# A change to a kernel

A Trainium2 kernel in raw Bass. Each change is traced through the code before it is run; then its result is given, and at the end why.

## The inputs

From the reference program:

~~~python
D_MODEL = 1024
BATCH = 1
SEQ = 512
DEPTH = 1
RET_HEADS = 4
RET_DK = 64
RET_DV = 128
RET_CHUNK = 128
NSA_HEADS = 8
NSA_GROUPS = 2
NSA_HPG = NSA_HEADS // NSA_GROUPS
NSA_DH = 64
CMP_LEN = 32
CMP_STRIDE = 16
CMP_HIDDEN = 128
SLC_LEN = 64
SLC_TOPK = 16
WIN = 512
NSA_QB = 64
D_FF = ((8 * D_MODEL + 3 * 256 - 1) // (3 * 256)) * 256
ROPE_THETA = 10000.0
EPS = 1e-6
NEG = -1e30
FORCE = 1e6
IN_SIZES = (RET_HEADS * RET_DK, RET_HEADS * RET_DK, RET_HEADS * RET_DV, RET_HEADS * RET_DV,
            NSA_HEADS * NSA_DH,
            NSA_GROUPS * NSA_DH, NSA_GROUPS * NSA_DH,
            NSA_GROUPS * NSA_DH, NSA_GROUPS * NSA_DH,
            NSA_GROUPS * NSA_DH, NSA_GROUPS * NSA_DH,
            3 * NSA_HEADS)
IN_COLS = sum(IN_SIZES)
IN_SPLITS = tuple(int(v) for v in np.cumsum(IN_SIZES)[:-1])
MIX_WIDTH = RET_HEADS * RET_DV + NSA_HEADS * NSA_DH
kernel_name = 'hybrid_retention_nsa_block'
_drawn_inputs = setup_inputs
def setup_inputs(seed: int = 0) -> dict:
    key = jax.random.key(seed)
    k = jax.random.split(key, 20)
    def nrm(kk, shape, s):
        return jax.random.normal(kk, shape, jnp.float32) * s
    L, D, DH = DEPTH, D_MODEL, NSA_DH
    return {
        'x': nrm(k[0], (BATCH, SEQ, D), 1.0),
        'c': nrm(k[1], (BATCH, D), 1.0),
        'ln_mix_g': 1.0 + nrm(k[2], (L, D), 0.02),
        'ln_ffn_g': 1.0 + nrm(k[3], (L, D), 0.02),
        'w_ada': nrm(k[4], (L, D, 6 * D), 0.5 * D ** -0.5),
        'b_ada': nrm(k[5], (L, 6 * D), 0.01),
        'w_in': nrm(k[6], (L, D, IN_COLS), D ** -0.5),
        'cmp_pe_k': nrm(k[7], (L, CMP_LEN, DH), 0.02),
        'cmp_w1_k': nrm(k[8], (L, CMP_LEN * DH, CMP_HIDDEN), (CMP_LEN * DH) ** -0.5),
        'cmp_w2_k': nrm(k[9], (L, CMP_HIDDEN, DH), CMP_HIDDEN ** -0.5),
        'cmp_pe_v': nrm(k[10], (L, CMP_LEN, DH), 0.02),
        'cmp_w1_v': nrm(k[11], (L, CMP_LEN * DH, CMP_HIDDEN), (CMP_LEN * DH) ** -0.5),
        'cmp_w2_v': nrm(k[12], (L, CMP_HIDDEN, DH), CMP_HIDDEN ** -0.5),
        'w_out': nrm(k[13], (L, MIX_WIDTH, D), MIX_WIDTH ** -0.5),
        'w_ff_gate': nrm(k[14], (L, D, D_FF), D ** -0.5),
        'w_ff_up': nrm(k[15], (L, D, D_FF), D ** -0.5),
        'w_ff_down': nrm(k[16], (L, D_FF, D), D_FF ** -0.5),
        'ln_final_g': 1.0 + nrm(k[17], (D,), 0.02),
    }
def setup_inputs(seed=0):
    import zlib
    import numpy as np
    out = dict(_drawn_inputs(seed))
    spreads = {}
    factors = {'ln_mix_g': 8.0,
     'ln_ffn_g': 8.0,
     'b_ada': 5.059,
     'cmp_pe_k': 8.0,
     'cmp_w1_k': 4.308,
     'cmp_w2_k': 4.128,
     'cmp_pe_v': 51.091,
     'ln_final_g': 8.009}
    for name, (base, spread) in spreads.items():
        noise = np.random.default_rng([zlib.crc32(name.encode()), seed]).standard_normal(out[name].shape)
        drawn = base * np.exp(spread * noise) if base else spread * noise
        out[name] = jnp.asarray(drawn.astype(out[name].dtype))
    for name, factor in factors.items():
        out[name] = (out[name] * factor).astype(out[name].dtype)
    return out
~~~

## The kernel

This version passes the check below. Parts that the changes do not touch are left out, as marked.

~~~python
from contextlib import ExitStack
import numpy as np
import concourse.bass as bass
from concourse import mybir
F32 = mybir.dt.float32
F32R = mybir.dt.float32r
ALU = mybir.AluOpType
ACT = mybir.ActivationFunctionType
AX = mybir.AxisListType
P = 128
T, D, DFF = 512, 1024, 2816
TT, KT, FT = T // P, D // P, DFF // P
RH, RDK, RDV = 4, 64, 128
NH, NG, HPG, DH = 8, 2, 4, 64
CL, CS, CHID = 32, 16, 128
NC = T // CS - CL // CS + 1
CP = 32
# ... lines 18 to 31 left out
U_IN, U_OUT, U_GU, U_DOWN = UPC * len(CHUNKS), KT, 2 * FT, FT
U0_OUT = U_IN
U0_GU = U0_OUT + U_OUT
U0_DOWN = U0_GU + U_GU
UNITS = U0_DOWN + U_DOWN
OUT_TAIL = KT // 2
DOWN_TAIL = 3
# ... lines 39 to 60 stand in the diff
ADA_START = 16
ADA_UNITS = 13
ADA_LAST = 5 * KT
ADA_FFN = U0_GU + 8
ADA_OPS = 2 * ADA_START
K_ID, K_MASK, K_ROPE, K_CMASK, K_VALID, K_CROPE = 0, 128, 256, 768, 896, 900
# ... lines 67 to 69 left out
def chunk_of(u):
    return (u % 2, u // 2) if u < 2 * UPC else divmod(u, UPC)
# ... lines 72 to 87 left out
def block_kernel(nc, x, c, ln_mix_g, ln_ffn_g, w_ada, b_ada, w_in, cmp_pe_k, cmp_w1_k, cmp_w2_k,
# ... lines 89 to 102 left out
    with ExitStack() as ctx:
        KB = 1024
        BASE = 16512
        def at(name, shape, dt, kb):
            return nc.alloc_sbuf_tensor_at(name, shape, dt, offset=BASE + int(kb * KB))
        small_at = [112 * KB + 4160]
        def small(name, shape, dt=F32):
            kb = small_at[0] / KB
            small_at[0] += (4 * int(np.prod(shape[1:])) + 31) // 32 * 32
            return at(name, shape, dt, kb)
# ... lines 113 to 124 left out
        R = 122
        xT = at("xT", [P, KT, T], F32, R)
        early = at("early", [P, EARLY, D], F32, R + 16)
        xs = at("xs", [P, TT, D], F32, R + 54)
        hf = at("hf", [P, 2, T], F32, R + 70)
        junk = at("junk", [P, D], F32, R + 74)
        QTh = at("QTh", [P, HPG, T], F32R, R)
# ... lines 132 to 138 stand in the diff
        rv = at("rv", [P, TT, RH * RDV], F32, R + 36.125)
        rg = at("rg", [P, TT, RH * RDV], F32, R + 44.125)
        stage = at("stage", [P, TT, 512], F32, R + 54)
        rot = at("rot", [P, TT, 512], F32, R + 62)
        rt = at("rt", [P, 2, 512], F32, R + 70)
        twice = at("twice", [P, TT, 2 * NG, 2, DH], F32, R + 74)
        PT = at("PT", [P, 2, NG, T], F32, R + 54)
        MB = at("MB", [P, 2, HPG, P], F32R, R + 62)
        mix = at("mix", [P, 2, D], F32, R + 66)
        decay = at("decay", [P, RH, T], F32, R + 74)
        hTf = at("hTf", [P, 2, KT, T], F32, 0)
        masks = at("masks", [P, T], F32, R + 82)
        sc = at("sc", [P, NH, CP], F32, 104)
        pc = at("pc", [P, NH, CP], F32, 105)
        pcT = at("pcT", [P, NG, P], F32, 106)
# ... lines 154 to 159 stand in the diff
        act = at("act", [P, FT, T], F32, R + 16)
        ah = at("ah", [P, SPLIT, T], F32R, R + 60)
        al = at("al", [P, SPLIT, T], F32R, R + 68)
        xb = at("xb", [P, 2, D], F32, R + 76)
        sg = at("sg", [P, 2, T], F32, R + 76)
        h2 = at("h2", [P, 2, 4, P], F32, 108)
        BD = small("BD", [P, NG, HPG * DH])
        w2 = small("w2", [P, 2, DH])
        identR = small("identR", [P, P], F32R)
        maskR = small("maskR", [P, P], F32R)
        KCh = small("KCh", [P, NG, CP], F32R)
        KCl = small("KCl", [P, NG, CP], F32R)
        rows = at("rows", [P, P], F32, 108)
        cols = small("cols", [P, 88])
        cs = small("cs", [P, KT])
        mods = small("mods", [P, 4, KT])
        crow = at("crow", [KT, P], F32, R + 53.25)
        ones = at("ones", [P, P], F32, R + 52.125)
        onesR = at("onesR", [P, P], F32R, R + 53.25)
        ssq = small("ssq", [P, TT])
        part = small("part", [P, 3])
# ... lines 181 to 187 stand in the diff
        pbias = small("pbias", [P, 2])
        assert small_at[0] <= 122 * KB, small_at[0] / KB
        kcr = at("kcr", [CP, P], F32, R + 52.625)
        ident = cst[:, K_ID:K_ID + P]
        def ats(i, p):
# ... lines 193 to 198 stand in the diff
        def sem(name):
            return ctx.enter_context(nc.semaphore(name))
        raw_in = [sem(f"raw_in{i}") for i in range(RAW)]
        early_in = [sem(f"early_in{i}") for i in range(EARLY)]
        rows_in, biases_in, ident_in, const_in, w1_in, w2_in = sem("rows_in"), sem("biases_in"), sem("ident_in"), sem("const_in"), sem("w1_in"), sem("w2_in")
        bias1_in, bias2_in = sem("bias1_in"), sem("bias2_in")
        gfin_in, decay_in = sem("gfin_in"), sem("decay_in")
        x_in = [sem(f"x_in{t}") for t in range(TT)]
        xagain_in = sem("xagain_in")
        out_done = [sem(f"out_done{t}") for t in range(TT)]
        w_hi, w_lo, w_lo2, unit_used, ada_used = sem("w_hi"), sem("w_lo"), sem("w_lo2"), sem("unit_used"), sem("ada_used")
        ones_set, rowsT, cols_ok, c_silu, mod_sum, mod_read = (sem(n) for n in ("ones_set", "rowsT", "cols_ok", "c_silu", "mod_sum", "mod_read"))
        w_scaled = sem("w_scaled")
        h2b_ok, sqv_done = sem("h2b_ok"), sem("sqv_done")
        h_full = sem("h_full")
        sq_done, xn_done, xT_ps, xT_ok, h_hi, h_lo = (sem(n) for n in ("sq_done", "xn_done", "xT_ps", "xT_ok", "h_hi", "h_lo"))
        proj_ev, roped, rotT, rot_hi, rot_lo = (sem(n) for n in ("proj_ev", "roped", "rotT", "rot_hi", "rot_lo"))
        pe_cols, pairs_ps, pairs_ok, mlp1, mlp1_bias, mlp1_silu, mlp2, kc_rot, bd_ok, kcT, kcT_hi, kcT_lo = (
            sem(n) for n in ("pe_cols", "pairs_ps", "pairs_ok", "mlp1", "mlp1_bias", "mlp1_silu", "mlp2", "kc_rot", "bd_ok", "kcT", "kcT_hi", "kcT_lo"))
        rg_ok = sem("rg_ok")
# ... lines 219 to 225 stand in the diff
        o_ps, x1_ok, sq2, xb_ok, xbT, h2_ok, h2_hi, h2_lo = (sem(n) for n in ("o_ps", "x1_ok", "sq2", "xb_ok", "xbT", "h2_ok", "h2_hi", "h2_lo"))
        gate_ps, up_ps, sg_ok, act_ok, a_hi, a_lo, a_used = (sem(n) for n in ("gate_ps", "up_ps", "sg_ok", "act_ok", "a_hi", "a_lo", "a_used"))
        d_ps, x2_ok, sq3, y_ok, y_high = (sem(n) for n in ("d_ps", "x2_ok", "sq3", "y_ok", "y_high"))
        gates_ok = sem("gates_ok")
        xn_done2 = sem("xn_done2")
        c_in, cT = sem("c_in"), sem("cT")
        y_ps, y_scaled = sem("y_ps"), sem("y_scaled")
        dve_step = sem("dve_step")
        block = ctx.enter_context(nc.Block())
        def unit(u):
            if u < U0_OUT:
# ... lines 237 to 241 left out
            if u < U0_GU:
                k = u - U0_OUT
                return w_out[k * P:(k + 1) * P, :], lambda s: s
            if u < U0_DOWN:
                f, up = divmod(u - U0_GU, 2)
                w = w_ff_up if up else w_ff_gate
                return (w[:, f * P:(f + 1) * P].rearrange("(k p) n -> p k n", p=P),
                        lambda s: s.rearrange("p (k n) -> p k n", k=KT))
            f = u - U0_DOWN
            return w_ff_down[f * P:(f + 1) * P, :], lambda s: s
# ... lines 252 to 257 stand in the diff
            if t < TT - 1:
                return ps[:, 4 + t, 0:P], ps[:, 4 + t, P:280]
            return ps[:, 4, 280:280 + P], ps[:, 5, 280:432]
        def piece_count(t, n):
            return 2 * t + n + 1
        def split(u, n):
            if U0_OUT + KT - OUT_TAIL <= u < U0_GU:
                k = u - U0_OUT - KT + OUT_TAIL
                return wxh[:, k, 0:n], wxl[:, k, 0:n]
            return wh[:, u % SPLIT, 0:n], wl[:, u % SPLIT, 0:n]
        def wait_low(engine, u):
            if u < U0_GU:
                engine.wait_ge(w_lo, u + 1)
            else:
                engine.wait_ge(w_lo2, u - U0_GU + 1)
# ... lines 273 to 275 left out
        def _(sp):
            def refill(n):
                if n >= RAW:
                    kind, j = ring[n - RAW]
                    if kind == "w":
                        wait_low(sp, j)
                    else:
                        sp.wait_ge(ada_used, ada_ops(j))
                kind, j = ring[n]
                slot = n % RAW
                if kind == "w":
                    src, view = unit(j)
                    sp.dma_start(view(raw[:, slot, :]), src).then_inc(raw_in[slot], 16)
                else:
                    g, k = divmod(j, KT)
                    col = ADA[g] * D
                    sp.dma_start(raw[:, slot, :], w_ada[k * P:(k + 1) * P, col:col + D]).then_inc(raw_in[slot], 16)
            def load_early(j):
                if j >= EARLY:
                    sp.wait_ge(ada_used, ada_ops(j - EARLY))
# ... lines 296 to 300 left out
            sp.dma_start(crow[:, :], c.rearrange("(r n) -> r n", n=P)).then_inc(c_in, 16)
            sp.dma_start(cst[:, 0:P], consts[:, 0:P]).then_inc(ident_in, 16)
            for t in range(TT):
                sp.dma_start(xs[:, t, :], x[t * P:(t + 1) * P, :]).then_inc(x_in[t], 16)
            for kind, j in items:
# ... lines 306 to 308 left out
                if (kind, j) == ("w", 2):
                    sp.dma_start(cst[:, P:K_N], consts[:, P:K_N]).then_inc(const_in, 16)
                if kind == "w" and j in (9, 11):
                    sp.wait_ge(ada_used, ADA_OPS)
                    i = (j - 9) // 2
                    sp.dma_start(w1[:, i, :, :], (cmp_w1_k, cmp_w1_v)[i].rearrange("(j p) n -> p j n", p=P)).then_inc(w1_in, 16)
                if (kind, j) == ("w", 14):
                    sp.dma_start(masks[:, :], consts[:, K_N:K_N + T]).then_inc(masks_in, 16)
                if (kind, j) == ("w", U0_OUT):
                    sp.wait_ge(pairs_ps, 2 * NG)
                    sp.dma_start(decay[:, :, :], decays).then_inc(decay_in, 16)
                if (kind, j) == ("w", U0_GU + 38):
                    sp.wait_ge(mod_read, 10)
                    sp.dma_start(gfin[:, :], ln_final_g.partition_broadcast(P)).then_inc(gfin_in, 16)
# ... lines 323 to 328 stand in the diff
            for t in range(TT):
                sp.wait_ge(y_ok, t + 1)
                sp.dma_start(out[t * P:(t + 1) * P, 0:HALF], xb[:, t % 2, 0:HALF]).then_inc(out_done[t], 16)
            for t in range(TT):
                sp.wait_ge(out_done[t], 32)
        @block.gpsimd
        def _(pool):
            pool.memset(rows[:, :], 0.0).then_inc(ones_set, 1)
            pool.memset(ones[:, :], 1.0).then_inc(ones_set, 1)
# ... lines 338 to 343 left out
            for dst, pe_ in ((56, cmp_pe_k), (72, cmp_pe_v)):
                pool.dma_start(rows[dst:dst + CL // 2, :].rearrange("j (l d) -> j l d", d=DH),
# ... lines 346 to 352 left out
                pool.tensor_tensor(lo, raw[:, slot, 0:n], hi.bitcast(F32), ALU.subtract).then_inc(w_lo2, 1)
            def power(n, buf):
                pool.wait_ge(var_ok, n)
                pool.tensor_tensor(buf, buf, expo[:, 0:buf.shape[1]], ALU.pow).then_inc(rstd_ok, 1)
            pool.wait_ge(ones_set, 4)
# ... lines 358 to 370 stand in the diff
                        power(N_X1 + t, rstd[:, t:t + 1])
                low(u)
            for t in range(TT):
                power(N_X2 + t, rstd[:, t:t + 1])
        @block.scalar
        def _(a):
            def wait_used(u):
                if u < U0_GU:
                    a.wait_ge(unit_used, u + 1)
                elif u < U0_DOWN:
                    f, up = divmod(u - U0_GU, 2)
# ... lines 382 to 384 left out
            def high(u):
# ... lines 386 to 392 left out
                if U0_OUT <= u < U0_GU or u >= U0_DOWN:
                    a.wait_ge(w_scaled, u - U0_OUT + 1 if u < U0_GU else U_OUT + u - U0_DOWN + 1)
                a.activation(split(u, n)[0], raw[:, slot, 0:n], ACT.Copy).then_inc(w_hi, 1)
# ... lines 396 to 409 left out
            a.activation(identR[:, :], ident, ACT.Copy).then_inc(consts_r, 1)
            a.wait_ge(rstd_ok, N_X)
            for t in (2, 3):
                a.activation(xs[:, t, :], xs[:, t, :], ACT.Copy, scale=rstd[:, t:t + 1]).then_inc(xn_done2, 1)
            def x_copy(k):
                a.wait_ge(xT_ps, k + 1)
                a.activation(xT[:, k, :], ps[:, k % 4, :], ACT.Copy).then_inc(xT_ok, 1)
# ... lines 417 to 422 left out
            for k in range(KT):
# ... lines 424 to 427 left out
                a.activation(hf[:, k % 2, :], xT[:, k, :], ACT.Identity, bias=mods[:, 1, k:k + 1],
                             scale=mods[:, 0, k:k + 1]).then_inc(h_full, 1)
                a.wait_ge(h_full, k + 1)
                a.activation(hTh[:, k, :], hf[:, k % 2, :], ACT.Copy).then_inc(h_hi, 1)
# ... lines 432 to 490 left out
            a.activation(maskR[:, :], cst[:, K_MASK:K_MASK + P], ACT.Copy).then_inc(consts_r, 1)
            a.wait_ge(ones_set, 2)
            a.activation(onesR[:, :], ones[:, :], ACT.Copy).then_inc(consts_r, 1)
            def key_high():
                a.wait_ge(kcT, 1)
                for g in range(NG):
                    ins = a.activation(KCh[:, g, :], ps[:, 7, 0:CP], ACT.Copy, scale=cst[:, K_GROUP + g:K_GROUP + g + 1])
                ins.then_inc(kcT_hi, 1)
            def cmp_exp(i):
                a.wait_ge(c_pre, i + 1)
                a.activation(pc[:, :, :], sc[:, :, :], ACT.Exp, scale=-1.0).then_inc(c_exp, 1)
            def cmp_copy(i):
                a.wait_ge(c_T, i + 1)
                a.activation(pcT[:, :, :], ps[:, 6, 0:2 * P].rearrange("p (g q) -> p g q", g=NG), ACT.Copy).then_inc(cT_ok, 1)
# ... lines 505 to 521 stand in the diff
                ins.then_inc(r_sq, 1)
            for v in range(U_IN):
                for ch in {7: [K_CMP], 8: [K_WIN], 12: [K_Q], 16: [K_RQK], 20: [K_RG]}.get(v, []):
                    evacuate(ch)
                if 2 * UPC <= v + 3 < U_IN:
# ... lines 527 to 531 left out
                if v == 15:
                    a.wait_ge(mlp1, 1)
                    hid = ps[:, 7, 0:2 * NG * CB].rearrange("p (i g n) -> p i g n", i=2, g=NG)
                    a.activation(pbias[:, :], hid[:, :, 0, CB - 1], ACT.Copy).then_inc(mlp1_bias, 1)
                    a.wait_ge(mlp1_bias, 1)
                    for kv in range(2):
                        ins = a.activation(hs[:, kv, :].rearrange("p (g n) -> p g n", g=NG), hid[:, kv, :, 0:CP], ACT.Silu,
# ... lines 539 to 543 left out
                    cmp_exp(0)
                if v == 22:
                    cmp_copy(0)
                if v == 23:
                    cmp_exp(1)
# ... lines 549 to 556 stand in the diff
                    cmp_copy(CT_AT[n])
                if n in SQ_AT:
                    ret_squares(SQ_AT[n])
                if n in M_AT:
# ... lines 561 to 566 stand in the diff
            for u in range(U0_OUT + SPLIT, U0_GU + SPLIT):
                high(u)
            def x1_square(t):
                a.wait_ge(x1_ok, t + 1)
                a.activation(xb[:, t % 2, :], x1[:, t, :], ACT.Square, accum_out=ssq[:, t:t + 1]).then_inc(sq2, 1)
            def modulate(t):
# ... lines 573 to 575 left out
                for k in range(4):
                    ins = a.activation(h2[:, 1, k, :], ps[:, 2 * t + 1, k * P:(k + 1) * P], ACT.Identity,
                                       bias=mods[:, 3, 4 + k:5 + k], scale=mods[:, 2, 4 + k:5 + k])
                ins.then_inc(h2b_ok, 1)
                a.wait_ge(h2b_ok, t + 1)
                a.activation(hTh[:, 4:8, t * P:(t + 1) * P], h2[:, 1], ACT.Copy).then_inc(h2_hi, 1)
                a.wait_ge(h2_ok, t + 1)
                a.activation(hTh[:, 0:4, t * P:(t + 1) * P], h2[:, 0], ACT.Copy).then_inc(h2_hi, 1)
# ... lines 584 to 588 left out
            def a_high(f):
# ... lines 590 to 592 left out
                a.activation(ah[:, f % SPLIT, :], act[:, f, :], ACT.Copy).then_inc(a_hi, 1)
# ... lines 594 to 605 left out
            def finish(t):
                a.wait_ge(y_scaled, piece_count(t, len(PIECES[t]) - 1))
                a.wait_ge(rstd_ok, N_X2 + t)
                a.activation(xb[:, t % 2, HALF:D], xb[:, t % 2, HALF:D], ACT.Copy, scale=rstd[:, t:t + 1]).then_inc(y_high, 1)
                a.wait_ge(y_high, t + 1)
                a.dma_start(out[t * P:(t + 1) * P, HALF:D], xb[:, t % 2, HALF:D]).then_inc(out_done[t], 16)
            for t in range(TT):
                for n, (c0, c1) in enumerate(PIECES[t]):
# ... lines 614 to 616 left out
                    a.activation(sqj[:, c0 % HALF:c0 % HALF + c1 - c0], x1[:, t, c0:c1], ACT.Square, accum_out=part[:, n:n + 1]).then_inc(sq3, 1)
# ... lines 618 to 621 left out
        def _(v_):
            d = v_
            steps = [0]
            def then(ins):
                steps[0] += 1
                ins.then_inc(dve_step, 1)
                d.wait_ge(dve_step, steps[0])
# ... lines 629 to 633 left out
            def ada_early(q, ops):
                for k in ops:
# ... lines 636 to 641 left out
                    if k == 0:
                        d.tensor_scalar(dst, src, cs[:, k:k + 1], None, ALU.mult).then_inc(ada_used, 1)
                    else:
                        d.wait_ge(ada_used, KT * q + k)
                        d.scalar_tensor_tensor(dst, src, cs[:, k:k + 1], dst, ALU.mult, ALU.add).then_inc(ada_used, 1)
            def ada(j):
# ... lines 648 to 655 left out
                if k == 0:
                    d.tensor_scalar(dst, raw[:, slot, :], cs[:, k:k + 1], None, ALU.mult).then_inc(ada_used, 1)
                else:
                    d.wait_ge(ada_used, ada_ops(j) - 1)
                    d.scalar_tensor_tensor(dst, raw[:, slot, :], cs[:, k:k + 1], dst, ALU.mult, ALU.add).then_inc(ada_used, 1)
            def mod_columns(n, i, c0, k0, k1, b_off, g_off):
                d.wait_ge(mod_sum, n)
                dst = mods[:, i, k0:k1]
                add = d.tensor_tensor(dst, ps[:, 7, c0:c0 + k1 - k0], cols[:, b_off + k0:b_off + k1], ALU.add)
# ... lines 665 to 673 left out
            d.tensor_scalar(rstd[:, :], ssq[:, :], 1.0 / D, EPS, ALU.mult, ALU.add).then_inc(var_ok, 1)
# ... lines 675 to 681 left out
            for t in range(TT // 2):
                d.tensor_scalar(xs[:, t, :], xs[:, t, :], rstd[:, t:t + 1], None, ALU.mult).then_inc(xn_done, 1)
            def mod_rows(n, ga, half, bank=7):
# ... lines 685 to 687 left out
                d.tensor_tensor(h, ps[:, bank, :], h, ALU.add).then_inc(mod_read, 1)
# ... lines 689 to 706 left out
            def scale_unit(u):
# ... lines 708 to 714 left out
                d.tensor_tensor(raw[:, slot, :], raw[:, slot, :], ga[:, :], ALU.mult).then_inc(w_scaled, 1)
# ... lines 716 to 725 left out
            def rope_chunk(r, tiles):
                for t in tiles:
# ... lines 728 to 733 left out
                    if r == 1:
# ... lines 735 to 737 left out
                        rotate(src, rope[:, t, :], NH, dst, lambda z: z.rearrange("p (g h) x -> p g h x", g=NG)).then_inc(roped, 1)
# ... lines 739 to 753 left out
            def compressed():
# ... lines 755 to 757 left out
                rotate(kc, cst[0:CP, K_CROPE:K_CROPE + P], NG, kcr[:, :].rearrange("p (g x) -> p g x", g=NG),
                       parts=CP).then_inc(kc_rot, 1)
# ... lines 760 to 766 left out
            def row_min(x, h):
                i = x // 2
                d.wait_ge(mx_ps, pair_count(x, HPG - 1 if i == 0 else h | 1 if i == 1 else h))
                w = (i + 1) * P
                c0 = h * w % T if i < 2 else 0
                for g in range(NG):
                    sp_ = ps[:, 4 + g, c0:c0 + w]
                    ins = d.tensor_tensor_reduce(out=sp_, in0=sp_, in1=masks[:, T - w:T], scale=1.0, scalar=3e38, op0=ALU.add, op1=ALU.min,
                                                 accum_out=mcol[:, x % 2, g * DH + h:g * DH + h + 1])
                ins.then_inc(mx_min, 1)
            def max_rows(x):
                d.wait_ge(mx_T, x + 1)
                d.tensor_tensor(MB[:, x % 2], ps[:, 4, 0:P].unsqueeze(1).broadcast_to([P, HPG, P]),
# ... lines 780 to 795 stand in the diff
                d.wait_ge(o_read, x + 1)
                d.wait_ge(c_mix, i + 1)
                y = mix[:, i % 2, 512:1024]
                d.tensor_tensor(y, y, tmpo[:, :], ALU.add).then_inc(b_mix, 1)
                d.wait_ge(b_mix, x + 1)
            def cmp_scores(i):
                d.wait_ge(cs_ps, i + 1)
                for g in range(NG):
                    ins = d.tensor_tensor(sc[:, g * HPG:(g + 1) * HPG, :],
                                          ps[:, 6, 0:2 * P].rearrange("p (h g n) -> p g h n", h=HPG, g=NG)[:, g],
                                          cmask[:, i, :].unsqueeze(1).broadcast_to([P, HPG, CP]), ALU.add)
                then(ins)
                then(d.tensor_reduce(mnc[:, :], sc[:, :, :], AX.X, ALU.min))
                d.tensor_tensor(sc[:, :, :], sc[:, :, :], mnc[:, :].unsqueeze(2).broadcast_to([P, NH, CP]), ALU.subtract).then_inc(c_pre, 1)
# ... lines 810 to 817 left out
            def cmp_out(i):
# ... lines 819 to 821 left out
                d.tensor_tensor(heads_view(mix[:, i % 2, 512:1024]), heads_view(ps[:, 7, :]),
                                mnc[:, :].unsqueeze(2).broadcast_to([P, NH, DH]), ALU.mult).then_inc(c_mix, 1)
            def ret_decay(i, p):
# ... lines 825 to 831 left out
                d.tensor_tensor(ats(i, p)[:, :, 0:i + 1], ps[:, 4:6, c0:c0 + w].rearrange("p a (j q) -> p a j q", q=P),
                                decay[:, 2 * p:2 * p + 2, (TT - 1 - i) * P:T].rearrange("p a (j q) -> p a j q", q=P),
                                ALU.mult).then_inc(r_dec, 1)
            def ret_var(i):
                d.wait_ge(r_sq, i + 1)
                d.tensor_scalar(yss[:, :], yss[:, :], 1.0 / RDV, EPS, ALU.mult, ALU.add).then_inc(var_ok, 1)
            def ret_norm(i):
                d.wait_ge(rstd_ok, N_RET + i)
                then(d.tensor_tensor(heads_view(tmpo[:, :], RH), heads_view(ps[:, 7, :], RH),
                                     yss[:, :].unsqueeze(2).broadcast_to([P, RH, RDV]), ALU.mult))
                d.scalar_tensor_tensor(mix[:, i % 2, 0:512], tmpo[:, :], 0.5, rg[:, i, :], ALU.mult, ALU.mult).then_inc(r_norm, 1)
# ... lines 843 to 847 left out
            def gate_out(t):
                d.wait_ge(proj_ev, TT * K_RG + t + 1)
                d.scalar_tensor_tensor(rg[:, t, :], rg[:, t, :], 1.0, ps[:, t, :], ALU.add, ALU.mult).then_inc(rg_ok, 1)
# ... lines 851 to 857 left out
            for v in range(U_IN):
# ... lines 859 to 878 left out
                if v == 9:
                    d.wait_ge(proj_ev, TT * (K_WIN + 1))
                    d.tensor_scalar(gates[:, :, :], gates[:, :, :], 0.5, 0.5, ALU.mult, ALU.add).then_inc(gates_ok, 1)
                if v == 18:
                    compressed()
                if v == 20:
                    key_low()
                    d.wait_ge(masks_in, 16)
                    d.wait_ge(mcol_set, 1)
# ... lines 888 to 909 left out
                    ada(j)
            row_min(3, 0)
            row_min(3, 1)
            cmp_gates(1)
# ... lines 914 to 927 stand in the diff
                    cmp_gates(CS_AT[n - 1])
                if n in CO_AT:
                    cmp_out(CO_AT[n])
                if n in RS_AT:
                    ret_decay(*RS_AT[n])
                if n in SQ_AT:
                    ret_var(SQ_AT[n])
                if n in NORM_AT:
                    ret_norm(NORM_AT[n])
                if n in M_AT:
                    mix_low(M_AT[n])
                if n - 1 in OUT_AT:
# ... lines 940 to 945 stand in the diff
                d.wait_ge(xagain_in, 16 * TT)
                d.tensor_tensor(x1[:, t, :], ps[:, 2 * t:2 * t + 2, :].rearrange("p b n -> p (b n)"), x1[:, t, :], ALU.add).then_inc(x1_ok, 1)
            def variance(t):
                d.wait_ge(sq2, t + 1)
                d.tensor_scalar(rstd[:, t:t + 1], ssq[:, t:t + 1], 1.0 / D, EPS, ALU.mult, ALU.add).then_inc(var_ok, 1)
            def normed(t):
                d.wait_ge(rstd_ok, N_X1 + t)
                d.tensor_scalar(xb[:, t % 2, :], x1[:, t, :], rstd[:, t:t + 1], None, ALU.mult).then_inc(xb_ok, 1)
# ... lines 954 to 989 left out
            for f in range(FT):
                d.wait_ge(sg_ok, f + 1)
                d.wait_ge(up_ps, f + 1)
                d.tensor_tensor(act[:, f, :], ps[:, 2 * (f % 2) + 1, :], sg[:, f % 2, :], ALU.mult).then_inc(act_ok, 1)
# ... lines 994 to 1010 left out
            def take(t, n):
                c0, c1 = PIECES[t][n]
                d.wait_ge(y_ps, 2 * t + c0 // HALF + 1)
                d.tensor_tensor(x1[:, t, c0:c1], ps[:, 2 * t + c0 // HALF, c0 % HALF:c0 % HALF + c1 - c0], x1[:, t, c0:c1],
                                ALU.add).then_inc(x2_ok, 1)
            def scale_final(t, n):
# ... lines 1017 to 1020 left out
                d.tensor_tensor(xb[:, t % 2, c0:c1], x1[:, t, c0:c1], gfin[:, c0:c1], ALU.mult).then_inc(y_scaled, 1)
# ... lines 1022 to 1027 left out
            def finish(t):
                d.wait_ge(rstd_ok, N_X2 + t)
                d.wait_ge(y_scaled, piece_count(t, 0))
                d.tensor_scalar(xb[:, t % 2, 0:HALF], xb[:, t % 2, 0:HALF], rstd[:, t:t + 1], None, ALU.mult).then_inc(y_ok, 1)
# ... lines 1032 to 1047 left out
        def _(pe):
            mm = pe.matmul
# ... lines 1050 to 1055 left out
            pe.transpose(ps[:, 5, 0:KT], crow[:, :], ident[0:KT, 0:KT]).then_inc(cT, 1)
            pe.wait_ge(rows_in, 16 * 2)
            pe.wait_ge(biases_in, 16 * 4)
            pe.transpose(ps[:, 4, 0:P], rows[:, :], ident).then_inc(rowsT, 1)
# ... lines 1060 to 1080 left out
            def sum_rows(g, half, bank=7):
                pe.wait_ge(ada_used, ada_ops(KT * (g + 1) - 1))
                src = acc2 if g == 5 else acc[:, g % 2, :]
                mm(ps[:, bank, :], ones[:, :], src[:, half * 512:(half + 1) * 512], start=True, stop=True).then_inc(mod_sum, 1)
# ... lines 1085 to 1123 left out
            def max_transpose(x):
                maxima_free()
                issued["block"] += 1
                pe.transpose(ps[:, 4, 0:P], mcol[:, x % 2, :], ident).then_inc(mx_T, 1)
            def scores(n):
                x, j = step(n)
                i, b = divmod(x, 2)
                if n:
                    pe.wait_ge(p_exp, NG * n)
# ... lines 1133 to 1146 left out
                for g, r_ in enumerate(groups):
                    mm(o[g], KTh[r_, b, ks], QTl[r_, :, qs], start=False, stop=False)
                for g, r_ in enumerate(groups):
                    mm(o[g], KTl[r_, b, ks], QTh[r_, :, qs], start=False, stop=False)
                pe.wait_ge(mb_ok, x + 1)
                for g, r_ in enumerate(groups):
                    ins = mm(o[g], onesR[r_, :], MB[r_, x % 2], start=False, stop=ahead or not masked)
                    if ahead or not masked:
                        ins.then_inc(st_ps, 1)
                if masked and not ahead:
                    for g in range(NG):
                        mm(o[g], maskR[:, :], eye, start=False, stop=True).then_inc(st_ps, 1)
            def values(n):
# ... lines 1160 to 1175 stand in the diff
                elif i == 1:
                    pe.wait_ge(cT_ok, 1)
                else:
                    pe.wait_ge(mix_lo, i - 1)
                qs = slice(i * P, (i + 1) * P)
                for h in range(HPG):
                    ins = product(ps[:, 6, h * NG * CP:(h + 1) * NG * CP], QTh[:, h, qs], QTl[:, h, qs],
                                  KCh[:, :, :].rearrange("p g n -> p (g n)"), KCl[:, :, :].rearrange("p g n -> p (g n)"), True, True)
                ins.then_inc(cs_ps, 1)
            def cmp_transposes(i):
                pe.wait_ge(c_exp, i + 1)
                for g in range(NG):
                    ins = pe.transpose(ps[:, 6, g * P:(g + 1) * P], pc[:, g * HPG:(g + 1) * HPG, :], ident)
                ins.then_inc(c_T, 1)
            def cmp_values(i):
# ... lines 1191 to 1193 left out
                elif i == 1:
                    pe.wait_ge(c_mix, 1)
# ... lines 1196 to 1211 left out
            def ret_values(i, p):
                pe.wait_ge(r_dec, 2 * i + p + 1)
                pe.wait_ge(proj_ev, TT * K_RV + (1 if i == 0 else TT))
                if p == 0 and i == 0:
                    pe.wait_ge(c_mix, 2)
# ... lines 1217 to 1224 left out
            def mix_transposes(i):
                pe.wait_ge(b_mix, 2 * (i + 1))
                pe.wait_ge(r_norm, i + 1)
                if i < TT - 1:
                    pe.wait_ge(c_mix, i + 2)
# ... lines 1230 to 1233 left out
            for v in range(U_IN):
# ... lines 1235 to 1311 left out
                if v == 19:
                    pe.wait_ge(kc_rot, 1)
                    pe.wait_ge(mod_read, 8)
                    pe.transpose(ps[:, 7, 0:CP], kcr[:, :], ident[0:CP, 0:CP]).then_inc(kcT, 1)
# ... lines 1316 to 1336 left out
            def half_rows(n):
                for x, h in PAIR_AT.get(n, []):
                    pair(x, h)
                if n in RS_AT:
                    ret_scores(*RS_AT[n])
            for n in range(SLOTS):
                if n % 2 == 0 and n // 2 < STEPS:
                    scores(n // 2)
# ... lines 1345 to 1350 stand in the diff
                    cmp_scores(CS_AT[n])
                if n in CT_AT:
                    cmp_transposes(CT_AT[n])
                if n in CO_AT:
                    cmp_values(CO_AT[n])
                for i, p in RV_AT.get(n, []):
                    ret_values(i, p)
                if n in M_AT:
                    mix_transposes(M_AT[n])
# ... lines 1360 to 1362 left out
                hi, lo = split(u, D)
                for b in range(2) if half is None else (half,):
                    cols_ = slice(b * 512, (b + 1) * 512)
                    ins = product(ps[:, 2 * t + b, :], stat[0], stat[1], hi[:, cols_], lo[:, cols_], first, last)
                return ins
# ... lines 1368 to 1389 stand in the diff
                pe.wait_ge(xb_ok, t + 1)
                for b in range(2):
                    for k in range(4):
                        ins = pe.transpose(ps[:, 2 * t + b, k * P:(k + 1) * P], xb[:, t % 2, (4 * b + k) * P:(4 * b + k + 1) * P], ident)
                    ins.then_inc(xbT, 1)
            wait_low(pe, U0_OUT + KT - 1)
            for t in range(TT):
                for k in range(KT - OUT_TAIL, KT):
                    ins = out_unit(t, k)
# ... lines 1399 to 1480 left out
def kernel(**inputs):
# ... lines 1482 to 1487 left out
    for name in _INS:
# ... lines 1489 to 1492 left out
        args.append(nc.dram_tensor(f"in_{name}", a.shape, _mybir.dt.from_np(a.dtype), kind="ExternalInput").ap())
    for name, a in zip(("consts", "decays"), shape_constants()):
        arrays[f"in_{name}"] = a
        args.append(nc.dram_tensor(f"in_{name}", a.shape, _mybir.dt.float32, kind="ExternalInput").ap())
    args.append(nc.dram_tensor("out_0", (T, D), _mybir.dt.float32, kind="ExternalOutput").ap())
# ... lines 1498 to 1500 left out
~~~

## The check

Each version is built for the chip and then run in the instruction-level simulator with its race detector on. The run must end, and the outputs must be finite and agree with the reference within bounds. A version can fail by a data race, a semaphore race, a deadlock, NaN or inf, wrong values, a read of memory that it has not written, or a refusal by the build. The simulator fills memory that was never written with NaN and refuses most reads of bytes that still belong to an earlier tile.

## Change 1, to the kernel above

~~~diff
--- before.py
+++ after.py
@@ -39,22 +39,27 @@
 HALF = D // 2
 PIECES = [[(0, HALF), (HALF, D)]] * (TT - 1) + [[(0, HALF), (HALF, 768), (768, D)]]
 SPLIT = 4
-DE = DH + 1
 GROUPS = 2 * TT
 STEP0 = [0, 1, 2, 4, 6, 9, 12, 16, 20]
 STEPS = STEP0[-1]
 PAIR_AT = {2: [(4, 0)], 4: [(4, 1)], 6: [(4, 2)], 7: [(4, 3)], 11: [(5, 0)], 12: [(5, 1)], 13: [(5, 2)], 14: [(5, 3)], 16: [(6, 0)], 17: [(6, 1)], 19: [(6, 2)], 21: [(6, 3)], 24: [(7, 0)], 26: [(7, 1)], 29: [(7, 2), (7, 3)]}
 MAX_AT = {0: 2, 2: 3, 9: 4, 15: 5, 22: 6, 30: 7}
-CS_AT = {9: 2, 21: 3}
-CT_AT = {13: 2, 23: 3}
-CO_AT = {0: 1, 16: 2, 25: 3}
-RS_AT = {8: (1, 0), 10: (1, 1), 18: (2, 0), 20: (2, 1), 27: (3, 0), 28: (3, 1)}
-RV_AT = {2: [(0, 0), (0, 1)], 10: [(1, 0)], 13: [(1, 1)], 19: [(2, 0)], 21: [(2, 1)], 29: [(3, 0)], 30: [(3, 1)]}
-SQ_AT = {3: 0, 13: 1, 21: 2, 30: 3}
-NORM_AT = {5: 0, 15: 1, 23: 2, 38: 3}
-M_AT = {7: 0, 17: 1, 27: 2}
+CS_AT = {14: 2, 24: 3}
+CT_AT = {16: 2, 27: 3}
+CO_AT = {0: 1, 19: 2, 30: 3}
+RS_AT = {10: (1, 0), 12: (1, 1), 20: (2, 0), 21: (2, 1), 27: (3, 0), 28: (3, 1)}
+RV_AT = {1: [(0, 0), (0, 1)], 13: [(1, 0)], 15: [(1, 1)], 23: [(2, 0)], 25: [(2, 1)], 32: [(3, 0)], 33: [(3, 1)]}
+SQ_AT = {5: 0, 15: 1, 25: 2, 34: 3}
+NORM_AT = {6: 0, 18: 1, 28: 2, 37: 3}
+M_AT = {11: 0, 21: 1, 31: 2}
 OUT_AT = {17: 0, 20: 1, 27: 2, 34: 3}
 SLOTS = 2 * (STEPS + 1)
+ENDS = STEP0[2::2]
+DEN_AT = {2 * e + 2: i for i, e in enumerate(ENDS)}
+DENT_AT = {2 * e + 3: i for i, e in enumerate(ENDS)}
+OT_AT = {2 * e + 4 + b: 2 * i + b for i, e in enumerate(ENDS) for b in range(2)}
+SUMMED = [n for x in range(2, GROUPS) for n in range(STEP0[x] + 1, STEP0[x + 1])]
+FILL = 3
 RAW = 7
 EARLY = 8
 ADA = [1, 0, 2, 4, 3, 5]
@@ -132,7 +137,8 @@
         QTl = at("QTl", [P, HPG, T], F32R, R + 8)
         KTh = at("KTh", [P, 2, T], F32R, R + 16)
         KTl = at("KTl", [P, 2, T], F32R, R + 20)
-        V = at("V", [P, TT, 2, NG, DE], F32, R + 24)
+        QTf = at("QTf", [P, 2, HPG, T], F32, R)
+        V = at("V", [P, TT, 2, NG, DH], F32, R + 24)
         rqT = at("rqT", [P, 2, T], F32, R + 28.125)
         rkT = at("rkT", [P, 2, T], F32, R + 32.125)
         w1 = at("w1", [P, 2, CL // 2, CHID], F32, R + 36.125)
@@ -154,6 +160,8 @@
         tmpo = at("tmpo", [P, T], F32, 107)
         sqj = at("sqj", [P, T], F32, 109)
         mcol = at("mcol", [P, 2, P], F32, 111)
+        OT = at("OT", [P, 2, T], F32, 40)
+        denR = sqj
         wxh = at("wxh", [P, OUT_TAIL, D], F32R, R + 16)
         wxl = at("wxl", [P, OUT_TAIL, D], F32R, R + 32)
         x1 = at("x1", [P, TT, D], F32, R)
@@ -181,7 +189,7 @@
         rstd = small("rstd", [P, TT])
         expo = small("expo", [P, TT])
         gates = small("gates", [P, TT, 3 * NH])
-        rgt = small("rgt", [P, NH])
+        rgt = small("rgt", [P, 2 * NH])
         mnc = small("mnc", [P, NH])
         yss = small("yss", [P, RH])
         hs = small("hs", [P, 2, 2 * CP])
@@ -193,6 +201,13 @@
             if i == 0:
                 return PT[:, 1, p, 0:2 * P].rearrange("p (a j q) -> p a j q", a=2, j=1)
             return hTf[:, p, :, (TT - 1) * P:T].rearrange("p (a j) q -> p a j q", a=2)
+        def sums(x):
+            i, b = divmod(x, 2)
+            if i < 2:
+                return hTf[:, b, :, 2 * P:3 * P].rearrange("p (g h) q -> p g h q", g=NG)
+            return QTf[:, b].rearrange("p h (t q) -> p t h q", q=P)[:, 0:NG]
+        def weights(n):
+            return sums(n) if n < 2 else PT[:, n % 2].rearrange("p g (h q) -> p g h q", h=HPG)
         rope = cst[:, K_ROPE:K_ROPE + TT * P].rearrange("p (t n) -> p t n", t=TT)
         cmask = cst[:, K_CMASK:K_CMASK + TT * CP].rearrange("p (t n) -> p t n", t=TT)
         ps = ctx.enter_context(nc.psum_tensor("ps", [P, 8, 512], F32))
@@ -219,7 +234,8 @@
         consts_r, var_ok, rstd_ok = sem("consts_r"), sem("var_ok"), sem("rstd_ok")
         N_X, N_RET, N_X1, N_X2 = 1, 2, 2 + TT, 2 + 2 * TT
         mx_ps, mx_min, mx_T, mb_ok, st_ps, p_exp, pv, o_read = (sem(n) for n in ("mx_ps", "mx_min", "mx_T", "mb_ok", "st_ps", "p_exp", "pv", "o_read"))
-        c_mix, b_mix, v_ones, mcol_set, masks_in = (sem(n) for n in ("c_mix", "b_mix", "v_ones", "mcol_set", "masks_in"))
+        c_mix, b_mix, mcol_set, masks_in = (sem(n) for n in ("c_mix", "b_mix", "mcol_set", "masks_in"))
+        p_sum, oT_ok, den_ps, den_ok, denT_ps, den_read, o_T = (sem(n) for n in ("p_sum", "oT_ok", "den_ps", "den_ok", "denT_ps", "den_read", "o_T"))
         cs_ps, c_pre, c_exp, c_den, c_T, cT_ok, c_o = (sem(n) for n in ("cs_ps", "c_pre", "c_exp", "c_den", "c_T", "cT_ok", "c_o"))
         r_s, r_dec, r_y, r_sq, r_norm = (sem(n) for n in ("r_s", "r_dec", "r_y", "r_sq", "r_norm"))
         mixT_ps, mix_hi, mix_lo = (sem(n) for n in ("mixT_ps", "mix_hi", "mix_lo"))
@@ -252,6 +268,8 @@
         def step(n):
             g = max(x for x in range(GROUPS) if STEP0[x] <= n)
             return g, n - STEP0[g]
+        def sum_count(n):
+            return SUMMED.index(n) + 1
         def pair_count(g, h):
             return HPG * g + h + 1
         def win_out(t):
@@ -323,6 +341,7 @@
                 if (kind, j) == ("w", U0_GU - 1):
                     sp.wait_ge(st_ps, NG * STEPS)
                     sp.wait_ge(cs_ps, TT)
+                    sp.wait_ge(den_ps, TT)
                     for t in range(TT):
                         sp.dma_start(x1[:, t, :], x[t * P:(t + 1) * P, :]).then_inc(xagain_in, 16)
                 refill(ring.index((kind, j)))
@@ -358,13 +377,24 @@
             power(N_X, rstd[:, :])
             pool.dma_start(ga1[:, :], b_ada[2 * D:3 * D].partition_broadcast(P)).then_inc(bias1_in, 16)
             pool.wait_ge(ada_used, ADA_OPS)
-            pool.memset(V[:, :, :, :, DH:DE], 1.0).then_inc(v_ones, 1)
             pool.wait_ge(mlp1, 1)
             pool.dma_start(ga2[:, :], b_ada[5 * D:6 * D].partition_broadcast(P)).then_inc(bias2_in, 16)
             pool.wait_ge(mod_read, 7)
             pool.memset(mcol[:, :, :], 0.0).then_inc(mcol_set, 1)
-            for i in range(TT):
-                power(N_RET + i, yss[:, :])
+            def weight_sum(n):
+                x, j = step(n)
+                i, b = divmod(x, 2)
+                pool.wait_ge(p_exp, NG * (n + 1))
+                if j == 1:
+                    pool.wait_ge(den_ps, i)
+                else:
+                    pool.wait_ge(p_sum, sum_count(n) - 1)
+                pool.tensor_tensor(sums(x), weights(n - 1) if j == 1 else sums(x), weights(n), ALU.add).then_inc(p_sum, 1)
+            for n in range(SLOTS):
+                if n - 1 in SQ_AT:
+                    power(N_RET + SQ_AT[n - 1], yss[:, :])
+                if n % 2 == 0 and n // 2 in SUMMED:
+                    weight_sum(n // 2)
             for u in range(U0_GU, UNITS):
                 if u == U0_GU + SPLIT:
                     for t in range(TT):
@@ -505,17 +535,33 @@
             def exp(n):
                 for g in range(NG):
                     a.wait_ge(st_ps, NG * n + g + 1)
-                    if n == 1:
+                    if n == 3:
                         a.wait_ge(r_y, 2)
-                    if n >= 2:
+                    if n >= 4:
                         a.wait_ge(pv, n - 1)
-                    a.activation(PT[:, n % 2, g, :], ps[:, g, :], ACT.Exp, scale=-1.0).then_inc(p_exp, 1)
+                        a.wait_ge(p_sum, sum_count(n - 2 if n - 2 in SUMMED else n - 1))
+                    a.activation(weights(n)[:, g], ps[:, g, :].rearrange("p (h q) -> p h q", h=HPG), ACT.Exp, scale=-1.0).then_inc(p_exp, 1)
+            def out_copy(x):
+                a.wait_ge(pv, STEP0[x + 1])
+                if x >= 2:
+                    a.wait_ge(o_T, x - 1)
+                a.activation(OT[:, x % 2, :], ps[:, 2 + x % 2, :], ACT.Copy).then_inc(oT_ok, 1)
+            squared = [0]
+            def den_copy(i):
+                a.wait_ge(den_ps, i + 1)
+                if squared[0]:
+                    a.wait_ge(r_sq, squared[0])
+                a.activation(denR[:, :], ps[:, 3, :], ACT.Copy).then_inc(den_ok, 1)
+                squared.append(i)
             def mix_high(i):
                 a.wait_ge(mixT_ps, i + 1)
                 a.activation(hTh[:, :, i * P:(i + 1) * P], ps[:, 6:8, :].rearrange("p b (k q) -> p (b k) q", k=4),
                              ACT.Copy).then_inc(mix_hi, 1)
             def ret_squares(i):
                 a.wait_ge(r_y, 2 * (i + 1))
+                if len(squared) > 1:
+                    a.wait_ge(denT_ps, squared[-1] + 1)
+                squared[0] = i + 1
                 for h in range(RH):
                     ins = a.activation(sqj[:, h * P:(h + 1) * P], ps[:, 7, h * P:(h + 1) * P], ACT.Square,
                                        accum_out=yss[:, h:h + 1])
@@ -549,8 +595,12 @@
             evacuate(K_RV)
             cmp_copy(1)
             for n in range(SLOTS):
+                if n % 2 == 0 and n // 2 - 1 in STEP0[1:]:
+                    out_copy(STEP0.index(n // 2 - 1) - 1)
                 if n % 2 == 0 and n // 2 < STEPS:
                     exp(n // 2)
+                if n in DEN_AT:
+                    den_copy(DEN_AT[n])
                 if n - 1 in CS_AT:
                     cmp_exp(CS_AT[n - 1])
                 if n in CT_AT:
@@ -561,6 +611,8 @@
                     mix_high(M_AT[n])
                 if n in OUT_AT:
                     high(U0_OUT + OUT_AT[n])
+            out_copy(GROUPS - 1)
+            den_copy(TT - 1)
             mix_high(TT - 1)
             a.wait_ge(pv, STEPS)
             a.wait_ge(r_norm, TT)
@@ -780,16 +832,22 @@
                                 cst[:, K_SEL:K_SEL + HPG].unsqueeze(2).broadcast_to([P, HPG, P]), ALU.mult).then_inc(mb_ok, 1)
             def heads_view(ap, n=NH):
                 return ap.rearrange("p (h x) -> p h x", h=n)
+            def den_gates(i):
+                d.wait_ge(denT_ps, i + 1)
+                r = rgt[:, :].rearrange("p (c h) -> p c h", h=HPG)
+                den = ps[:, 3, :].rearrange("p (h c z) -> p c h z", h=HPG, z=CP)[:, :, :, 0]
+                ins = d.reciprocal(r, den)
+                ins.then_inc(den_read, 1)
+                d.wait_ge(den_read, i + 1)
+                then(d.tensor_tensor(rgt[:, :], rgt[:, :], gates[:, i, NH:3 * NH], ALU.mult))
             def add_branch(x):
-                i, b = divmod(x, 2)
-                d.wait_ge(pv, STEP0[x + 1])
-                o = ps[:, 2:4, 0:HPG * DE].rearrange("p g (h e) -> p g h e", e=DE)
-                r = rgt[:, :].rearrange("p (g h) -> p g h", g=NG)
-                then(d.reciprocal(r, o[:, :, :, DH]))
-                then(d.tensor_tensor(rgt[:, :], rgt[:, :], gates[:, i, (b + 1) * NH:(b + 2) * NH], ALU.mult))
+                b = x % 2
+                d.wait_ge(o_T, x + 1)
                 if x:
                     d.wait_ge(b_mix, x)
-                d.tensor_tensor(tmpo[:, :].rearrange("p (g h e) -> p g h e", g=NG, e=DH), o[:, :, :, 0:DH],
+                r = rgt[:, b * NH:(b + 1) * NH].rearrange("p (g h) -> p g h", g=NG)
+                d.tensor_tensor(tmpo[:, :].rearrange("p (g h e) -> p g h e", g=NG, e=DH),
+                                ps[:, 3, :].rearrange("p (h g e) -> p g h e", h=HPG, g=NG),
                                 r.unsqueeze(3).broadcast_to([P, NG, HPG, DH]), ALU.mult).then_inc(o_read, 1)
             def mix_branch(x):
                 i = x // 2
@@ -914,14 +972,16 @@
             row_min(3, 2)
             row_min(3, 3)
             for n in range(SLOTS):
-                if n % 2 and n // 2 in STEP0[1:]:
-                    add_branch(STEP0.index(n // 2) - 1)
+                if n in OT_AT:
+                    add_branch(OT_AT[n])
                 for x, h in PAIR_AT.get(n, []):
                     row_min(x, h)
                 if n in MAX_AT:
                     max_rows(MAX_AT[n])
-                if n % 2 and n // 2 in STEP0[1:]:
-                    mix_branch(STEP0.index(n // 2) - 1)
+                if n in OT_AT:
+                    mix_branch(OT_AT[n])
+                if n in DENT_AT:
+                    den_gates(DENT_AT[n])
                 if n in CS_AT:
                     cmp_scores(CS_AT[n])
                 if n - 1 in CS_AT:
@@ -940,6 +1000,10 @@
                     low(U0_OUT + OUT_AT[n - 1])
                 if n + 1 in OUT_AT:
                     scale_unit(U0_OUT + OUT_AT[n + 1])
+            den_gates(TT - 1)
+            for x in (GROUPS - 2, GROUPS - 1):
+                add_branch(x)
+                mix_branch(x)
             mix_low(TT - 1)
             def residual(t):
                 d.wait_ge(d_ps, t + 1)
@@ -1160,16 +1224,42 @@
                 x, j = step(n)
                 i, b = divmod(x, 2)
                 if n == 0:
-                    pe.wait_ge(v_ones, 1)
                     pe.wait_ge(proj_ev, TT * (K_RV + 1))
-                if j == 0 and x:
+                if j == 0 and x >= 2:
+                    if b:
+                        pe.wait_ge(o_read, x - 1)
+                    else:
+                        pe.wait_ge(oT_ok, x - 1)
+                pe.wait_ge(p_exp, NG * (n + 1))
+                for g in range(NG):
+                    ins = mm(ps[g * DH:(g + 1) * DH, 2 + b, :].rearrange("p (h q) -> p h q", h=HPG), V[:, j, b, g, :], weights(n)[:, g],
+                             start=j == 0, stop=j == i)
+                ins.then_inc(pv, 1)
+            def den_sums(i):
+                pe.wait_ge(oT_ok, 2 * i + 2)
+                if i:
+                    pe.wait_ge(p_sum, sum_count(ENDS[i] - 1))
+                else:
+                    pe.wait_ge(p_exp, NG * 2)
+                for b in range(2):
+                    for g in range(NG):
+                        c = CP * (NG * b + g)
+                        ins = mm(ps[c:c + 1, 3, :].rearrange("p (h q) -> p h q", h=HPG), ones[:, 0:1], sums(2 * i + b)[:, g], start=True, stop=True)
+                ins.then_inc(den_ps, 1)
+            def den_transposes(i):
+                pe.wait_ge(den_ok, i + 1)
+                for h in range(HPG):
+                    ins = pe.transpose(ps[:, 3, h * P:(h + 1) * P], denR[:, h * P:(h + 1) * P], ident)
+                ins.then_inc(denT_ps, 1)
+            def out_transposes(x):
+                pe.wait_ge(oT_ok, x + 1)
+                if x % 2:
                     pe.wait_ge(o_read, x)
-                for g in range(NG):
-                    pe.wait_ge(p_exp, NG * n + g + 1)
-                    for h in range(HPG):
-                        ins = mm(ps[:, 2 + g, h * DE:(h + 1) * DE], PT[:, n % 2, g, h * P:(h + 1) * P], V[:, j, b, g, :],
-                                 start=j == 0 and h == 0, stop=j == i and h == HPG - 1)
-                ins.then_inc(pv, 1)
+                else:
+                    pe.wait_ge(den_read, x // 2 + 1)
+                for h in range(HPG):
+                    ins = pe.transpose(ps[:, 3, h * P:(h + 1) * P], OT[:, x % 2, h * P:(h + 1) * P], ident)
+                ins.then_inc(o_T, 1)
             def cmp_scores(i):
                 if i == 0:
                     pe.wait_ge(kcT_lo, 1)
@@ -1345,6 +1435,12 @@
                     half_rows(n)
                 if n % 2 and n >= 3:
                     values(n // 2 - 1)
+                if n in DEN_AT:
+                    den_sums(DEN_AT[n])
+                if n in DENT_AT:
+                    den_transposes(DENT_AT[n])
+                if n in OT_AT:
+                    out_transposes(OT_AT[n])
                 if n in MAX_AT:
                     max_transpose(MAX_AT[n])
                 if n in CS_AT:
@@ -1368,22 +1464,30 @@
             def out_unit(t, k):
                 tok = slice(t * P, (t + 1) * P)
                 return two_halves(t, U0_OUT + k, (hTh[:, k, tok], hTl[:, k, tok]), k == 0, k == KT - 1)
-            wait_low(pe, U0_OUT + 1)
+            wait_low(pe, U0_OUT + FILL - 1)
             pe.wait_ge(mix_lo, TT - 1)
             pe.wait_ge(p_exp, NG * STEPS)
             pe.wait_ge(mb_ok, GROUPS)
-            for k in range(2):
+            out_unit(0, 0)
+            den_sums(TT - 1)
+            out_unit(2, 0)
+            den_transposes(TT - 1)
+            out_unit(0, 1)
+            out_transposes(GROUPS - 2)
+            out_unit(2, 1)
+            out_transposes(GROUPS - 1)
+            for k in range(2, FILL):
                 for t in (0, 2):
                     out_unit(t, k)
             mix_transposes(TT - 1)
             pe.wait_ge(o_read, GROUPS)
-            out_unit(1, 0)
-            out_unit(1, 1)
+            for k in range(FILL):
+                out_unit(1, k)
             pe.wait_ge(mix_lo, TT)
             for k in range(KT - OUT_TAIL):
-                if k >= 2:
+                if k >= FILL:
                     wait_low(pe, U0_OUT + k)
-                for t in range(TT) if k >= 2 else (TT - 1,):
+                for t in range(TT) if k >= FILL else (TT - 1,):
                     ins = out_unit(t, k)
                 ins.then_inc(unit_used, 1)
             def h2_transposes(t):
~~~

### Trace

1. Hunks in order.
 - Tables: CS/CT/CO/RS/RV/SQ/NORM/M slots move; DEN_AT, DENT_AT, OT_AT, SUMMED, FILL are new; DE is dropped.
 - Buffers: QTf over QTh/QTl, V narrowed to DH, OT at 40 KB, denR = sqj, rgt doubled.
 - Views `sums` and `weights`; semaphores p_sum, oT_ok, den_ps, den_ok, denT_ps, den_read, o_T; v_ones is removed.
 - SP: x1 load also waits den_ps.
 - Pool: V memset removed; weight_sum and interleaved powers added.
 - ACT: exp into `weights`, out_copy, den_copy, extra wait in ret_squares.
 - DVE: den_gates; add_branch reads bank 3.
 - PE: values produce transposed output in banks 2/3; den_sums, den_transposes, out_transposes; the tail is reordered.

2. Tables by hand. STEP0 gives ENDS = [2, 6, 12, 20], DEN_AT = {6, 14, 26, 42}, DENT_AT = {7, 15, 27, 43}, OT_AT = {8, 9, 16, 17, 28, 29, 44, 45}, SUMMED = [3, 5, 7, 8, 10, 11, 13, 14, 15, 17, 18, 19]. SLOTS is 42, so the last DEN, DENT and two OT entries miss the loop; each engine has a tail for them: `den_sums(TT - 1)`, `out_copy(GROUPS - 1)`, `den_copy(TT - 1)`, `den_gates(TT - 1)`.

3. Space. Small storage starts at 118848. BD 2048, w2 512, identR 512, maskR 512, KCh 256, KCl 256, cols 352, cs 32, mods 128, ssq 32, part 32, rstd 32, expo 32, gates 384, rgt 64, mnc 32, yss 32, hs 512, pbias 32 sum to 5792, giving 124640 against 124928. The 32 added bytes fit by these lines. V ends at R+28, below rqT. What lies at 40 KB is in left-out lines 113-124.

4. Do `sums` regions hold live data? For i < 2 they are tile-2 columns of hTh/hTl. exp(0) follows st_ps from scores(0), which PE issues after the projections; the Trainium skill says matmuls complete in program order. mix_high(2) rewrites these columns in slot 31, after den_sums(1) in slot 14. For i >= 2 they are query tiles 0 and 1 of QTh/QTl. Their first writer, weight_sum(7), waits p_exp 16, hence scores(7); tile 0/1 scores, pairs and cmp_scores precede that. x1 lands here only after `sp.wait_ge(den_ps, TT)`.

5. PT reuse. exp(4) overwrites weights(2): pv 3 covers values(2), and sum_count(3) = 1 covers the pool read. exp(8): step 6 is not in SUMMED, so sum_count(7), which reads weights(6). exp(18): sum_count(17). At exp(3) PT[:,1] also held ats(0,p), and `a.wait_ge(r_y, 2)` closes it. Weights 0 and 1 never touch PT.

6. Pool order and deadlock. At n=6, power needs ret_var(0) of slot 5, then weight_sum(3) needs p_exp 8 and den_ps 1. PE slot 6 den_sums(0) needs oT_ok 2; ACT slot 6 does out_copy(1) first, on pv 2 from PE slot 5. At n=16 the power needs r_sq 2, from ACT slot 15, from r_y 4 and denT_ps 2 at PE slot 15; exp(8) needs only weight_sum(7) from n=14. At n=26 the power needs r_sq 3 from slot 25, then weight_sum(13) needs den_ps 3 from slot 26. The last summed step 19 is at n=38. No cycle appears.

7. Bank 2/3 hand-over. Values for even x wait `oT_ok, x - 1`: x=6 needs five copies, x=0..4. Odd x waits `o_read, x - 1`, both earlier transposed branches. den_sums waits oT_ok 2i+2; den_transposes waits den_ok; out_transposes(even) waits den_read; odd waits o_read x. Bank 3 therefore has one user at a time. OT slot x%2 is refilled after o_T x-1, the read of x-2.

8. Could den_copy read garbage rows? Only partitions 0, 32, 64, 96 get sums, but values(x odd) wrote all 128 partitions of bank 3 first, as two 64-partition halves. The other rows are finite and land in transposed columns with z != 0, which den_gates skips. By the Trainium skill the clear is per bank × quadrant, so four start=True rows in separate quadrants do not disturb each other.

9. Layout. Row c = 32(2b+g) becomes column h·128+32(2b+g); rgt is (b,g,h), and `gates[:, i, NH:3 * NH]` has the same order. OT row g·64+e transposes to h·128+g·64+e, read as `(h g e)`. The values agree. `ones` at R+52.125 clears V, rg and wxl, and is overwritten only by act, much later.

10. denR against ret_squares on sqj. Slot 6 waits r_sq 1; slot 15 waits denT_ps 2; slot 25 waits denT_ps 2 again; slot 26 waits r_sq 3; slot 34 waits denT_ps 3; the tail waits r_sq 4. Between den_copy(0) and den_copy(1), den_ps 2 orders through PE.

11. tmpo on DVE. The old `then` waits in add_branch are gone. ret_norm(2) in slot 28 reads tmpo last, and add_branch(5) in slot 29 rewrites it; add_branch itself waits only on o_T 6 and b_mix 5, and the end of ret_norm is in left-out lines 843 to 847. Is that a race? It is a write after an earlier read on one queue, not a read after write. The skill says VectorE is strict FIFO and warns about stale reads after writes; this hazard is the opposite direction. Unless the left-out lines at the end of ret_norm wait for that read, the pair stays exposed to the detector, so some doubt remains.

12. Moved ret/cmp slots. Bank 7 runs ret(0) 1, norm 6, mix(0) 11, ret(1) 13/15, norm 18, cmp 19, mix(1) 21, ret(2) 23/25, norm 28, cmp 30, mix(2) 31, ret(3) 32/33. RS at 12 and 21 now coincides with a pair; half_rows issues the pair first, and DVE row_min also precedes ret_decay. The bank-4/5 waits are in left-out lines 1085-1123.

13. Tail. out_unit(0,·) and (2,·) use banks 0, 1, 4, 5, gated by p_exp 40 and mb_ok 8; the interleaved transposes stay in bank 3. out_unit(1,·) uses 2/3 after o_read 8. Each tile gets k = 0..2 once, and the loop adds k = 0..2 only for tile 3. wait_low to unit U0_OUT+2 is met, since low for it runs in slot 28. SP blocking on den_ps at U0_GU-1 holds back only later units.

14. Weighing: the riskiest new access is Pool writing sums over QTh/QTl, closed by `pool.wait_ge(p_exp, NG * (n + 1))` and the den_ps wait. The tmpo rewrite and the unseen 40 KB neighbour are the residual risks. The forecast is that the version passes.

Verdict before the run: it passes the check (chance of passing: 77 in 100).

### Result

The version passed the check.

## Why change 1 passed

A near version failed with a data race:

~~~text
RaceCondition: Single-core race (core 0)
READ(QTf_70) without proper synchronization with prior op WRITE(x1_96) that updates xagain_in to 16, but this READ only waited on xagain_in >= 0. The prior op is SDMA packets on HWDGE queue of SP (qSPDynamicHW) engines 0,1,2,3,4,5,6,7,8,9,10,11,12,13,14,15 (#81 on engine 0).
Prior Instruction I-273 :  SP DMACopy wait:S[cs_ps]>=4 out=[dt.float32@x1_96_set:[[4096, 128], [1, 1024]]] in=[dt.float32@in_x_set:[[1024, 128], [1, 1024]]] queue=qSPDynamicHW mode=Copy oob_is_err=True cce_op=AluOpType.bypass single_packet=False ant_dge_precooked=True  update:S[xagain_in]+=16
[cut]
~~~

From that version to this one:

~~~diff
--- before.py
+++ after.py
@@ -342,4 +342,5 @@
                     sp.wait_ge(st_ps, NG * STEPS)
                     sp.wait_ge(cs_ps, TT)
+                    sp.wait_ge(den_ps, TT)
                     for t in range(TT):
                         sp.dma_start(x1[:, t, :], x[t * P:(t + 1) * P, :]).then_inc(xagain_in, 16)
~~~

The easiest place to break is the second life of the query bytes. `QTf = at("QTf", [P, 2, HPG, T], F32, R)` and `x1 = at("x1", [P, TT, D], F32, R)` both cover the 16 KB from R. The change makes `sums(x)` for groups 4 to 7 live there, so these bytes are still needed after the last scores. `weight_sum(19)` updates them, and `den_sums(TT - 1)` reads them only in the tail, after `out_unit(0, 0)`.

Before the change, `sp.wait_ge(st_ps, NG * STEPS)` (40) and `sp.wait_ge(cs_ps, TT)` (4) sufficed: scores and compressed scores were the last printed users of QTh and QTl. Now `sp.wait_ge(den_ps, TT)` covers the new reader. The last denominator matmul increments `den_ps`, and `den_sums(3)` first waits for `p_sum` 12, so the Pool work is covered too.

The near version lacks only that line. Its message shows I-273 writing `x1_96` after `wait:S[cs_ps]>=4`, and a READ of `QTf_70` that waited on `xagain_in >= 0`. The reading instruction is not named; a `den_sums(3)` matmul is likely. The rule is from the Trainium skill's overview: engines run independently, and unsynchronised access to the same memory is a hazard. The message enforces it.

On a chip. No chip run of this version is shown, and a pass in the simulator leaves that open.

The trace in hindsight. Step 4 decided it, with the line "x1 lands here only after `sp.wait_ge(den_ps, TT)`"; step 14 ranked the Pool write over the queries higher and did not name the x1 load.

Step 13 is false in "holds back only later units": the wait stands before `refill(ring.index((kind, j)))`, so unit U0_GU-1 itself is held too. No cycle follows, because `den_sums(3)` needs none of that unit.

The other recounted figures hold: 12 summed steps, 42 slots, 124640 bytes against 124928.

The tmpo rewrite of step 11 drew no report in the simulator; a left-out line at the end of ret_norm, `d.wait_ge(r_norm, i + 1)`, orders it after the read. Steps 3 and 12 rested on left-out lines for the 40 KB neighbour and the bank 4/5 waits.

To carry over. When a change gives an aliased buffer a later reader, recheck every wait that releases those bytes to the next owner: here the x1 load had to wait for the last `den_sums`, not only for the last scores.
